# A change to a kernel

A Trainium2 kernel in raw Bass. Each change is traced through the code before it is run; then its result is given, and at the end why.

## The inputs

From the reference program:

~~~python
D_MODEL = 1024
BATCH = 1
SEQ = 512
DEPTH = 1
DEC_BATCH = 8
DEC_SEQ = 1
PAST_LEN = 4096
PAGE_SIZE = 128
N_META = 16
MLA_HEADS = 8
Q_LORA = 384
KV_LORA = 256
NOPE_DIM = 64
ROPE_DIM = 32
V_DIM = 64
ROPE_THETA = 10000.0
Q_BLOCK = 128
RET_HEADS = 4
RET_DK = 128
RET_DV = 128
RET_CHUNK = 128
D_FF = 2816
CONV_W = 3
LN_EPS = 1e-5
RMS_EPS = 1e-6
ALPHA = (2 * DEPTH) ** 0.25
BETA = (8 * DEPTH) ** -0.25
IN_SIZES = (Q_LORA, KV_LORA, ROPE_DIM, RET_HEADS * RET_DK, RET_HEADS * RET_DK, RET_HEADS * RET_DV, RET_HEADS * RET_DV, D_MODEL, D_MODEL)
N_IN = Q_LORA + KV_LORA + ROPE_DIM + 2 * RET_HEADS * RET_DK + 2 * RET_HEADS * RET_DV + 2 * D_MODEL
kernel_name = 'mla_retention_convffn_hybrid_step'
~~~

The reference program's inputs, by name, type and shape:

~~~text
x_prompt: float32 [1, 512, 1024]
x_sample: float32 [8, 1, 1024]
cache_kv_latent: float32 [1, 320, 128, 256]
cache_k_rope: float32 [1, 320, 128, 32]
state_retention: float32 [1, 8, 4, 128, 128]
state_ffn_conv: float32 [1, 8, 2, 2816]
page_table: int32 [8, 32]
meta_tokens: float32 [16, 1024]
ln0_g: float32 [1024]
ln0_b: float32 [1024]
w_in: float32 [1, 1024, 4768]
q_norm_g: float32 [1, 384]
kv_norm_g: float32 [1, 256]
w_uq: float32 [1, 384, 8, 96]
w_uk: float32 [1, 256, 8, 64]
w_uv: float32 [1, 256, 8, 64]
ret_gn_g: float32 [1, 512]
w_attn_out: float32 [1, 512, 1024]
w_ret_out: float32 [1, 512, 1024]
w_o: float32 [1, 1024, 1024]
ln1_g: float32 [1, 1024]
ln1_b: float32 [1, 1024]
w_ffn_in: float32 [1, 1024, 5632]
conv_w: float32 [1, 3, 2816]
conv_b: float32 [1, 2816]
w_ffn_out: float32 [1, 2816, 1024]
ln2_g: float32 [1, 1024]
ln2_b: float32 [1, 1024]
~~~

## The kernel

This version passes the check below. Parts that the changes do not touch are left out, as marked.

~~~python
from contextlib import ExitStack, contextmanager
import numpy as np
import concourse.bass as bass
from concourse import mybir
ALU = mybir.AluOpType
ACT = mybir.ActivationFunctionType
F32 = mybir.dt.float32
F32R = mybir.dt.float32r
I32 = mybir.dt.int32
AX = mybir.AxisListType.X
P = 128
D = 1024
KT = D // P
SEQ, META, DEC = 512, 16, 8
COLS = DEC + META + SEQ
HALF = COLS // 2
T0 = DEC + META
NT = 5
# ... lines 19 to 22 left out
DFF = 2816
FT = DFF // P
# ... lines 25 to 36 left out
def tile_cols(t):
    return (0, T0) if t == 0 else (T0 + P * (t - 1), P)
# ... lines 39 to 83 left out
class Count:
    def __init__(self, sem, step=1, start=0):
        self.sem, self.step, self.n, self.term, self.inside = sem, step, start, 0, False
    def add(self, k=1):
        assert not k or not Count.looping or self.inside, f"not declared in the loop: {self.sem}"
        self.n += k
    def after(self, k=1):
        self.add(k)
        assert self.n > 0, f"a wait against zero: {self.sem}"
        return self.term + self.n * self.step
    looping = False
# ... lines 95 to 100 left out
        Count.looping = True
        yield i
        Count.looping = False
# ... lines 104 to 108 left out
def build(nc, ins, outs):
    ctx = ExitStack()
    with ctx:
        consts = {k: nc.inline_tensor(v, name=k + "_const") for k, v in shape_constants().items()}
# ... lines 113 to 123 left out
        XH = fixed("x_hi", [P, KT, COLS], F32R)
        XL = fixed("x_lo", [P, KT, COLS], F32R)
# ... lines 126 to 132 left out
        SQ = fixed("square_consts", [P, 5, P])
        SMALL = fixed("small_consts", [P, 66])
        VT = fixed("vectors_T", [P, 9])
        CV = fixed("conv_T", [P, 88])
        PV = fixed("conv_prev_T", [P, FT, 2 * DEC])
# ... lines 138 to 140 left out
        EPS = fixed("eps", [P, 2])
        STAT = fixed("stats", [P, NT, 2, 6])
        MV = fixed("mean_var", [P, NT, 2])
        SDV = fixed("std", [P, NT])
        RSV = fixed("rstd", [P, NT])
# ... lines 146 to 156 left out
            return nc.alloc_sbuf_tensor_at(name, shape, dt, offset=base + arena + off)
        def plan(start, *items):
            got, off = [], start
            for name, shape, *dt in items:
                got.append(at(name, off, shape, *dt))
# ... lines 162 to 170 stand in the diff
            ("rk", [P, COLS]), ("rv", [P, COLS]), ("rg", [P, COLS]), ("rot_swap", [P, COLS]),
            ("rot_tmp", [P, COLS]), ("rq_dec", [P, 4, P]), ("k_dec", [P, NT, P]), ("v_tok", [P, NT, P]),
            ("k_tok0", [P, P]), ("v_blocks", [P, DEC, P]), ("inner", [P, 4, P]), ("inner0", [P, T0]),
            ("states", [P, NT, P]), ("state_s", [P, DEC, P]), ("o_T", [P, COLS]), ("o_cent", [P, COLS]),
            ("o_sq", [P, COLS]), ("o_rstd", [P, COLS]))
        (CTOK, QN, CNT, MR, KRT, KRO, UQ, UK, TQ, QT, KTB, VB, UKT, SG), e2 = plan(
# ... lines 177 to 181 left out
        (QSQ, RIN), _ = plan(e2, ("lat_sq", [P, 3, COLS]), ("lat_rms", [P, COLS]))
        (EX, SD, PTS), e3 = plan(e2, ("probs", [P, 2, 528]), ("diag", [P, 2, P]), ("probs_T", [P, 2, NT, P]))
        (PGC,), _ = plan(0, ("pages_c", [P, 2, NPAGES, KVL]))
        (CTX, QAB, UV), _ = plan(e3, ("c_tok0", [T0, KVL]), ("q_abs", [P, 2, DEC, HEADS]), ("w_uv", [P, 2, 512]))
        assert PGC.shape[2] * KVL * 4 == 32768
        (PGR, SCB, PB, QRB, SSM, OL, SPART, OPART, QNW, QRW), e4 = plan(
# ... lines 188 to 203 left out
        XS = at("x_sum_T", 84000, [P, KT, COLS])
# ... lines 205 to 214 left out
        PS = ctx.enter_context(nc.psum_tensor("PS", [P, 8, 512], F32))
        def pair(p, lo=0, hi=P):
# ... lines 217 to 219 left out
        def head_space(hh, lo, n, rows=P):
# ... lines 221 to 223 left out
        xT_scr = nc.dram_tensor("x_T_scratch", (P, KT, COLS), F32, kind="Internal").ap()
        g_scr = nc.dram_tensor("gate_scratch", (2, KT, P, COLS), F32, kind="Internal").ap()
        s_free = [sem(f"psum_free{p}") for p in range(4)]
        s_fa = [sem(f"psum_full_for_act{p}") for p in range(4)]
        s_fd = [sem(f"psum_full_for_dve{p}") for p in range(4)]
        s_act, s_dve, s_pool = sem("act_own_order"), sem("dve_own_order"), sem("pool_own_order")
        s_win = [sem(f"weights_landed{j}") for j in range(2)]
        s_whi, s_wsplit, s_done = sem("weights_hi"), sem("weights_split"), sem("slot_done")
        s_x = [sem(f"x_landed{t}") for t in range(NT)]
        names = ("consts_landed consts2_landed vectors_T_ready stats_ready std_ready x_gained x_scaled "
                 "x_normed ln_turned x_hi_ready x_split x_tok_stored swap_ready k_feat q_feat g_ready "
                 "head_done sn_ready state_landed state_stored inner_ready tok_ready ot_ready sq_ready "
                 "sd_ready final_state_stored lat_sq lat_sd lat_normed tok_out_ready out_stored "
                 "head_w_landed proj_done q_heads_ready uk_T_ready scores_full nmax_ready exp_ready "
                 "probs_ready probs_turned probs_back attn_done gate_full gate_stored0 gate_stored1 "
                 "kr_landed idx_in gate_free0 gate_free1 idx_ready rope_pages0 rope_pages1 rope_turned "
                 "rope_back chunk_turned odd_turned ct_act ct_dve pair_scored q_staged parts_back "
# ... lines 241 to 247 stand in the diff
            sem(n)
        s_pg = [[sem(f"pages_landed{j}_{c}") for c in range(NCH)] for j in range(2)]
        S = sems
        w_in = ins["w_in"][0].rearrange("(k p) n -> p k n", p=P)
        w_ffi = ins["w_ffn_in"][0].rearrange("(k p) n -> p k n", p=P)
        w_ffo = ins["w_ffn_out"][0].rearrange("(k p) n -> p k n", p=P)
        w_ao = ins["w_attn_out"][0].rearrange("(k p) n -> p k n", p=P)
        w_ro = ins["w_ret_out"][0].rearrange("(k p) n -> p k n", p=P)
        w_o = ins["w_o"][0].rearrange("(k p) n -> p k n", p=P)
        w_uq = ins["w_uq"][0].rearrange("(k p) h n -> p k h n", p=P)
        w_uk = ins["w_uk"][0].rearrange("(k p) h n -> p k (h n)", p=P)
        w_uv = ins["w_uv"][0].rearrange("(k p) h n -> p k (h n)", p=P)
# ... lines 260 to 270 left out
        COL_A, COL_B = slice(0, T0 + 2 * P), slice(T0 + 2 * P, COLS)
# ... lines 272 to 276 left out
        def evac_cols(t):
            c0, r = tile_cols(t)
            return slice(c0, c0 + r), r
# ... lines 280 to 283 left out
        def _(sp):
# ... lines 285 to 288 left out
            def slot(par, parts, first=False):
                if not first:
                    sp.wait_ge(raw_free.sem, raw_free.after())
                for dst, src in parts:
                    sp.dma_start(dst, src).then_inc(s_win[par], 16)
            def cols_slot(n, w, c0, c1, nk=8, k0=0, first=False):
                par = buf(n)
                slot(par, [(RAW[:, par, 0:nk, 0:P], w[:, k0:k0 + nk, bass.ds(c0, P)]),
# ... lines 297 to 319 stand in the diff
            sp.dma_start(HC[:], consts["ret_head"].ap()).then_inc(c2, 16)
            sp.dma_start(SMALL[:], consts["small"].ap()).then_inc(c2, 16)
            sp.dma_start(CN[:].rearrange("p a b -> p (a b)"),
                         ins["state_ffn_conv"][0].rearrange("b j f -> (b j) f")).then_inc(c2, 16)
            for q in range(4):
                sp.dma_start(PTI[q:P:4, :], ins["page_table"].rearrange("b j -> j b"),
                             allow_slow_non_contiguous=True).then_inc(c2, 16)
            st_dram = ins["state_retention"][0].rearrange("b h k v -> k b h v")
# ... lines 328 to 331 left out
            def state_store(h):
                sp.wait_ge(inner.sem, inner.after())
                sp.dma_start(outs[4][0, 0, bass.ds(h, 1)].rearrange("h k v -> k (h v)"), RS[:, NT - 1, :]
                             ).then_inc(S["final_state_stored"], 16)
                sp.wait_ge(sn.sem, sn.after())
                sp.dma_start(sto_dram[:, :, bass.ds(h, 1), :].rearrange("k b h v -> k b (h v)"), ST[:]
# ... lines 338 to 344 stand in the diff
                cols_slot(0, w_in, i * P + (OFF_RK + P), i * P + (OFF_RV + P))
                cols_slot(1, w_in, i * P + (OFF_RQ + P), i * P + (OFF_RG + P))
                state_store(i)
                sp.wait_ge(ot.sem, ot.after())
# ... lines 349 to 361 left out
            sp.dma_start(MR[64:P, :], consts["mla_rope"].ap()).then_inc(S["idx_in"], 16)
            sp.dma_start(UV[:], w_uv).then_inc(S["idx_in"], 16)
            def head_weights(p):
                hw = S["head_w_landed"]
                for hh in range(2):
                    src = w_uq[:, :, bass.ds(p * 2 + hh, 1), :].rearrange("p k h n -> p k (h n)")
                    sp.dma_start(UQ[:, :, hh, 0:QD_], src[:, :, 0:QD_]).then_inc(hw, 16)
                    sp.dma_start(UQ[:, :, hh, QD_:QD_ + 16], src[:, :, QD_ - 16:QD_]).then_inc(hw, 16)
                    sp.dma_start(UQ[:, :, hh, QD_ + 16:P], src[:, :, NOPE:NOPE + 16]).then_inc(hw, 16)
# ... lines 371 to 373 left out
            def store(dst, src):
                sp.dma_start(dst, src).then_inc(S["out_stored"], 16)
# ... lines 376 to 408 left out
            sp.wait_ge(s_done, N_MERGE + 6)
# ... lines 410 to 413 left out
            for j, name in enumerate(("ln1_g", "ln1_b")):
                sp.dma_start(GB1[:, j, :], ins[name][0].partition_broadcast(P)).then_inc(S["gb_landed"], 16)
# ... lines 416 to 420 left out
            for part, nf in enumerate(FFN_TILES):
# ... lines 422 to 430 left out
                if part == 0:
                    sp.wait_ge(S["x_normed"], 2 * NT)
                    for j, name in enumerate(("ln2_g", "ln2_b")):
                        sp.dma_start(GB2[:, j, :], ins[name][0].partition_broadcast(P)).then_inc(S["gb_landed"], 16)
# ... lines 435 to 439 left out
            for b in range(DEC):
                k, r = divmod(b, 4)
                store(outs[9][0, b, 1].rearrange("(f p) -> f p", p=P), CST[r:4 * FT:4, 1 + k, :])
            y_out = Count(S["x_normed"], start=2 * NT)
# ... lines 444 to 451 left out
        def _(pool):
            chain = Count(S["pool_own_order"])
            turned = Count(S["ln_turned"])
            scaled, gb = Count(S["x_scaled"]), Count(S["gb_landed"], 16)
            def norm_end(x, t, bias):
                r = tile_cols(t)[1]
# ... lines 458 to 469 stand in the diff
                nc.gpsimd.tensor_copy(
                    IDB[:, par, :], IDX[:, bass.ds(b, 1), :].rearrange("p b c -> p (b c)")).then_inc(chain.sem, 1)
                pool.wait_ge(chain.sem, chain.after())
            def chunk(par, c):
# ... lines 474 to 497 left out
            with loop(pool, 3, {chain: 2, s_full: 2, weighed: 2 * NCH}) as i:
                for par in range(2):
                    pool.wait_ge(s_full.sem, s_full.after())
                    rows_of(par, i * 2 + (2 + par))
                    pool.sem_inc(S["go_on"])
                    rope_page(par)
                    for c in range(NCH):
                        pool.wait_ge(weighed.sem, weighed.after())
                        pool.sem_inc(S["go_on"])
                        chunk(par, c)
            pool.wait_ge(gb.sem, gb.after(4))
            for t in range(NT):
                norm_end(YK, t, GB2)
        @block.scalar
        def _(act):
            chain = Count(S["act_own_order"])
            landed = [Count(s_win[j], 16) for j in range(2)]
            reuse = Count(s_done)
            done = Count(s_done)
            fa = [Count(s_fa[p]) for p in range(4)]
            def hi(n, nk=8, first=False):
                par = buf(n)
                act.wait_ge(landed[par].sem, landed[par].after(2))
# ... lines 521 to 528 stand in the diff
                nc.scalar.activation(SDV[0:r, t:t + 1], MV[0:r, t, 1:2], ACT.Sqrt, bias=EPS[0:r, 0:1]
                                     ).then_inc(S["std_ready"], 1)
# ... lines 531 to 554 stand in the diff
                    ins_ = nc.scalar.activation(two(SW[lo:lo + 64, :]), pair(0, 64 - lo, 128 - lo), ACT.Copy,
                                                scale=scale)
                ins_.then_inc(S["swap_ready"], 1)
            def centred():
                act.wait_ge(fa[2].sem, fa[2].after())
                nc.scalar.activation(two(OC[:]), pair(2), ACT.Copy)
                nc.scalar.activation(two(OSQ[:]), pair(2), ACT.Square).then_inc(S["sq_ready"], 1)
            def deviation():
                act.wait_ge(fa[3].sem, fa[3].after())
                nc.scalar.activation(two(ORS[:]), pair(3), ACT.Sqrt, bias=EPS[:, 0:1]).then_inc(S["sd_ready"], 1)
            def ret_head(prev, n_next):
                if prev:
                    hi(1)
                act.wait_ge(fa[0].sem, fa[0].after())
                if prev:
# ... lines 570 to 572 left out
                nc.scalar.activation(two(RV[:]), pair(1), ACT.Copy).then_inc(s_free[1], 1)
# ... lines 574 to 598 left out
            nc.scalar.activation(two(QN[:, 0, :]), pair(0), ACT.Copy).then_inc(s_free[0], 1)
            act.wait_ge(done.sem, done.after())
            nc.scalar.activation(two(QN[:, 1, :]), pair(1), ACT.Copy).then_inc(s_free[1], 1)
            act.wait_ge(fa[0].sem, fa[0].after())
            nc.scalar.activation(two(QN[:, 2, :]), pair(0), ACT.Copy).then_inc(chain.sem, 1)
# ... lines 604 to 612 left out
            nc.scalar.activation(two(CNT[:, 0, :]), pair(0), ACT.Copy).then_inc(s_free[0], 1)
            act.wait_ge(done.sem, done.after())
            nc.scalar.activation(two(CNT[:, 1, :]), pair(1), ACT.Copy).then_inc(chain.sem, 1)
# ... lines 616 to 624 left out
            act.sem_inc(S["gate_stored0"], 16)
            act.sem_inc(S["gate_stored1"], 16)
# ... lines 627 to 696 left out
            def exp_sample(par):
                act.wait_ge(shifted.sem, shifted.after())
                nc.scalar.activation(PB[:, par, 0:33], SCB[:, par], ACT.Exp, scale=SCALE).then_inc(S["exp_s"], 1)
            def parts_back(a):
                act.wait_ge(scored.sem, scored.after())
                nc.scalar.activation(SPART[:, a, :], PS[:, 4 + a, :], ACT.Copy).then_inc(S["parts_back"], 1)
            def rope_back(par, half, bank):
                act.wait_ge(rope_t.sem, rope_t.after())
                nc.scalar.activation(RTT[:, par, 4 * half:4 * half + 4, :].rearrange("p c s -> p (c s)"),
                                     PS[:, bank, :], ACT.Copy).then_inc(S["rope_back"], 1)
            def ret_hi():
                act.wait_ge(S["pv_chunk"], (DEC - 2) * NCH + 5)
                nc.scalar.activation(BH[:], BT[:], ACT.Copy).then_inc(S["ab_hi"], 1)
# ... lines 710 to 734 left out
            hi(N_MERGE + 2, 4)
            act.wait_ge(S["a_done"], 1)
            nc.scalar.activation(AH[:], AT[:], ACT.Copy).then_inc(S["ab_hi"], 1)
            hi(N_MERGE + 3, 4)
            m_added = Count(S["m_added"])
            def merged_hi(jj):
                act.wait_ge(m_added.sem, m_added.after())
                nc.scalar.activation(MH[:, 2 * jj:2 * jj + 2, :], GWA[:], ACT.Copy, scale=0.5).then_inc(S["m_hi"], 1)
            hi(N_MERGE + 4, 4)
            merged_hi(0)
            hi(N_MERGE + 5, 4)
            merged_hi(1)
            hi(N_MERGE + 6, 4)
            hi(N_MERGE + 7, 4)
            hi(N_O)
# ... lines 750 to 760 stand in the diff
                for j in range(2):
                    last = nc.scalar.activation(XH[:, 4 * j:4 * j + 4, cols], PS[:, 5 + 2 * j, :].rearrange(
                        "p (k c) -> p k c", c=P)[:, :, 0:r], ACT.Copy)
                last.then_inc(S["x_hi_ready"], 1)
            def hi_behind(n, tiles):
                act.wait_ge(S["o_full"], tiles)
                reuse.add(-1)
                hi(n)
            hi_behind(N_O + 2, 2)
            hi_behind(N_O + 3, 4)
            deviation_of(0)
            hi_behind(N_OB, 10)
            deviation_of(1)
            row_hi(0)
            hi_behind(N_OB + 1, 12)
            deviation_of(2)
# ... lines 777 to 787 left out
            def conv_start(m, f):
# ... lines 789 to 793 left out
                nc.scalar.activation(AB[:, m, 2 + HALF - DEC:], PS[:, 2 * m + 1, 0:HALF], ACT.Copy).then_inc(chain.sem, 1)
# ... lines 795 to 797 left out
                nc.scalar.activation(css(f), PS[:, 2 * m, 0:DEC].rearrange("p (k r) -> p k r", k=2),
                                     ACT.Copy).then_inc(s_free[m], 1)
                act.wait_ge(chain.sem, chain.after(0))
                nc.scalar.activation(ACC[:, m, DEC:], AB[:, m, 0:META + SEQ], ACT.Identity,
                                     scale=CV[:, bass.ds(f, 1)], bias=CV[:, bass.ds(f + 3 * FT, 1)])
# ... lines 803 to 805 left out
            for part, nf in enumerate(FFN_TILES):
                f0 = sum(FFN_TILES[:part])
                def ffn_in_pair(i, next_a, next_b):
# ... lines 809 to 814 left out
                    for m in range(2):
                        act.wait_ge(h_ready.sem, h_ready.after())
                        nc.scalar.activation(FH[:, bass.ds(i * 2 + m, 1), :].rearrange("p a c -> p (a c)"), HF[:, m],
                                             ACT.Copy).then_inc(S["h_hi"], 1)
# ... lines 819 to 828 left out
                def out_cols(jj, hi_a, hi_b):
                    act.wait_ge(done.sem, done.after())
                    hi_a()
                    if not last:
                        act.wait_ge(fa[0].sem, fa[0].after())
                        nc.scalar.activation(two(TT[:, bass.ds(jj * 2, 1), :].rearrange("p a c -> p (a c)")), pair(0),
                                             ACT.Copy).then_inc(s_free[0], 1)
                    act.wait_ge(done.sem, done.after())
                    if not last:
                        nc.scalar.activation(two(TT[:, bass.ds(jj * 2 + 1, 1), :].rearrange("p a c -> p (a c)")),
                                             pair(1), ACT.Copy).then_inc(s_free[1], 1)
# ... lines 840 to 852 left out
        def _(dve):
            chain = Count(S["dve_own_order"])
            whi = Count(s_whi)
            fd = [Count(s_fd[p]) for p in range(4)]
            done = Count(s_done)
            V = nc.vector
            def lo(n, nk=8):
                par = buf(n)
                dve.wait_ge(whi.sem, whi.after())
                V.tensor_tensor(WL[:, par, 0:nk], RAW[:, par, 0:nk], WH[:, par, 0:nk].bitcast(F32), ALU.subtract
                                ).then_inc(s_wsplit, 1)
            def lo_quarter(n, q):
                par, k = buf(n), slice(2 * q, 2 * q + 2)
                if q == 0:
                    dve.wait_ge(whi.sem, whi.after())
                last = V.tensor_tensor(WL[:, par, k], RAW[:, par, k], WH[:, par, k].bitcast(F32), ALU.subtract)
                if q == 3:
                    last.then_inc(s_wsplit, 1)
            std, x_hi = Count(S["std_ready"]), Count(S["x_hi_ready"])
            def norm_begin(x, t, gain):
                r = tile_cols(t)[1]
                for j in range(2):
                    V.bn_stats(STAT[0:r, t, j, :], x[0:r, t, 512 * j:512 * j + 512]).then_inc(chain.sem, 1)
                    chain.add()
                dve.wait_ge(chain.sem, chain.after(0))
                V.bn_aggr(MV[0:r, t, :], STAT[0:r, t, :, :].rearrange("p a b -> p (a b)")).then_inc(S["stats_ready"], 1)
                dve.wait_ge(stats.sem, stats.after())
                V.scalar_tensor_tensor(x[0:r, t, :], x[0:r, t, :], MV[0:r, t, 0:1], gain[0:r, 0, :], ALU.subtract,
                                       ALU.mult).then_inc(chain.sem, 1)
# ... lines 882 to 916 stand in the diff
            c2 = Count(S["consts2_landed"], 16)
            dve.wait_ge(c2.sem, c2.after(8))
            def rotate(dst, scale, s_out):
                dve.wait_ge(swap_ready.sem, swap_ready.after())
                V.tensor_tensor(TP[:], SW[:], RR[:, 1, :], ALU.mult)
                V.scalar_tensor_tensor(two(dst), pair(0), scale, two(RR[:, 0, :]), ALU.mult, ALU.mult).then_inc(chain.sem, 1)
                dve.wait_ge(chain.sem, chain.after())
                V.tensor_tensor(dst, dst, TP[:], ALU.add).then_inc(s_out, 1)
# ... lines 925 to 927 left out
            def outputs_back(h):
                dve.wait_ge(fd[3].sem, fd[3].after())
                V.tensor_copy(OT[:, DEC:T0], PS[:, 7, DEC:T0])
                V.tensor_copy(OT[:, T0:], PS[:, 6, :])
                dve.wait_ge(fd[2].sem, fd[2].after())
                dve.wait_ge(state_landed.sem, state_landed.after())
                V.scalar_tensor_tensor(ST[:].rearrange("p (a b) v -> p a (b v)", a=2),
                                       ST[:].rearrange("p (a b) v -> p a (b v)", a=2), head_const(h, C_G1, 1),
                                       PS[:, 4:6, :], ALU.mult, ALU.add).then_inc(S["sn_ready"], 1)
            def sample_back():
                dve.wait_ge(fd[3].sem, fd[3].after())
                V.tensor_copy(OT[:, 0:DEC], PS[:, 6, 0:DEC]).then_inc(S["ot_ready"], 1)
            def readout(h):
                dve.wait_ge(sd_ready.sem, sd_ready.after())
                dve.wait_ge(g_ready.sem, g_ready.after())
                V.reciprocal(ORS[:], ORS[:]).then_inc(chain.sem, 1)
                dve.wait_ge(chain.sem, chain.after())
                V.tensor_tensor(OC[:], OC[:], ORS[:], ALU.mult).then_inc(chain.sem, 1)
# ... lines 946 to 950 left out
            def ret_head(h, prev):
# ... lines 952 to 962 left out
                dve.wait_ge(fd[2].sem, fd[2].after())
# ... lines 964 to 966 left out
                dve.wait_ge(fd[3].sem, fd[3].after())
# ... lines 968 to 974 left out
                dve.wait_ge(fd[2].sem, fd[2].after())
                dve.wait_ge(fd[3].sem, fd[3].after())
# ... lines 977 to 998 left out
            V.tensor_scalar(IDX[:, :, NCH], PTI[:], 4.0, SMALL[:, 24:25], ALU.mult, ALU.add).then_inc(chain.sem, 1)
# ... lines 1000 to 1011 left out
            def rotated(p, j):
                dve.wait_ge(chain.sem, chain.after(0))
                V.tensor_tensor(two(TQ[R0, 0, :]), pair(p, 96, 128), two(MR[R1, :]), ALU.mult)
                V.tensor_tensor(two(TQ[R0, 1, :]), pair(p, 64, 96), two(MR[R0, :]), ALU.mult).then_inc(chain.sem, 1)
                dve.wait_ge(chain.sem, chain.after())
            rotated(1, 0)
            for j in range(2):
                V.tensor_tensor(KTB[R0, j, :], TQ[R0, 0, :], TQ[R0, 1, :], ALU.add).then_inc(chain.sem, 1)
# ... lines 1020 to 1022 left out
            V.tensor_tensor(KRT[0:32, :], TQ[R0, 0, :], TQ[R0, 1, :], ALU.add).then_inc(s_free[1], 1)
# ... lines 1024 to 1214 left out
            merge_full = Count(S["merge_full"])
# ... lines 1216 to 1272 left out
            o_full = Count(S["o_full"])
# ... lines 1274 to 1278 left out
            row_full = Count(S["row_full"])
# ... lines 1280 to 1300 left out
                V.scalar_tensor_tensor(y, y, RSV[0:r, t:t + 1], GB1[0:r, 1, :], ALU.mult, ALU.add).then_inc(S["x_normed"], 1)
# ... lines 1302 to 1349 left out
            def residual(t):
                p = t % 2
                r = tile_cols(t)[1]
                dve.wait_ge(fd[p].sem, fd[p].after())
# ... lines 1354 to 1357 left out
            first, gelu, h_hi = Count(S["conv_first"]), Count(S["gelu_done"]), Count(S["h_hi"])
            def conv(m, f):
                dve.wait_ge(first.sem, first.after())
                V.scalar_tensor_tensor(ACC[:, m, DEC:], AB[:, m, 1:1 + META + SEQ],
                                       CV[:, bass.ds(f + FT, 1)], ACC[:, m, DEC:], ALU.mult, ALU.add).then_inc(chain.sem, 1)
                chain.add()
                V.scalar_tensor_tensor(
                    ACC[:, m, 0:DEC], PV[:, bass.ds(f, 1), 1:2 * DEC:2].rearrange("p a c -> p (a c)"),
                    CV[:, bass.ds(f + FT, 1)], ACC[:, m, 0:DEC], ALU.mult, ALU.add).then_inc(chain.sem, 1)
# ... lines 1367 to 1369 left out
                V.scalar_tensor_tensor(
                    ACC[:, m, 0:DEC].rearrange("p (k r) -> p k r", k=2), css(f), CV[:, bass.ds(f + 2 * FT, 1)],
                    ACC[:, m, 0:DEC].rearrange("p (k r) -> p k r", k=2), ALU.mult, ALU.add).then_inc(S["conv_acc"], 1)
            for part, nf in enumerate(FFN_TILES):
# ... lines 1374 to 1377 left out
                def ffn_in_pair(i, next_a, next_b, skip):
# ... lines 1379 to 1381 left out
                    for m in range(2):
                        if m == 0:
                            dve.wait_ge(fd[2].sem, fd[2].after())
# ... lines 1385 to 1387 left out
                        V.tensor_tensor(two(HF[:, m]), two(GL[:, m]), pair(2 + m), ALU.mult).then_inc(S["h_ready"], 1)
                    for m in range(2):
                        dve.wait_ge(h_hi.sem, h_hi.after())
                        fm = bass.ds(i * 2 + m, 1)
                        V.tensor_tensor(FL[:, fm, :].rearrange("p a c -> p (a c)"), HF[:, m],
                                        FH[:, fm, :].rearrange("p a c -> p (a c)").bitcast(F32), ALU.subtract
                                        ).then_inc(s_free[2 + m], 1)
# ... lines 1395 to 1400 left out
                def out_cols(jj, lo_a, lo_b):
                    lo_a()
                    if last_part:
                        tt = TT[:, bass.ds(jj * 2, 2), :]
                        for m in range(2):
                            if m == 0:
                                dve.wait_ge(fd[0].sem, fd[0].after())
# ... lines 1408 to 1410 left out
                            V.tensor_tensor(two(t_), two(t_), pair(m), ALU.add).then_inc(s_free[m], 1)
# ... lines 1412 to 1421 left out
            dve.wait_ge(fd[3].sem, fd[3].after())
            V.tensor_copy(CST[0:2 * FT, 0, :], PS[0:2 * FT, 6, 0:P]).then_inc(S["cst_ready"], 1)
            for k in range(2):
                V.tensor_copy(CST[0:4 * FT, 1 + k, :], PS[0:4 * FT, 7, k * P:(k + 1) * P]).then_inc(S["cst_ready"], 1)
            dve.wait_ge(S["x_normed"], 2 * NT)
# ... lines 1427 to 1432 left out
        def _(pe):
            T = nc.tensor
            free = [Count(s_free[p]) for p in range(4)]
            split = Count(s_wsplit)
            def tile(par, m, nk, xh, xl, k0, p, done=None, start=True, stop=True, halves=(0, 1), ks=None):
                for k in ks or range(nk):
                    for w, xs in ((WH, (xh, xl)), (WL, (xh,))):
                        for j, x in enumerate(xs):
                            for half in halves:
                                bank = 2 * p + half
                                last = T.matmul(PS[:, bank, 0:HALF], w[:, par, k, m * P:(m + 1) * P],
                                                x[:, k0 + k, half * HALF:(half + 1) * HALF],
                                                start=start and k == 0 and w is WH and j == 0,
                                                stop=stop and k == nk - 1 and w is WL)
                if done is not None:
                    last.then_inc(done, 1)
            def small(p, lhs, rhs, done):
                for half in range(2):
                    for i, (a, b) in enumerate(zip(lhs, rhs)):
# ... lines 1452 to 1465 stand in the diff
                    pe.wait_ge(taken.sem, taken.after())
                c, r = evac_cols(t)
                for k in range(KT):
                    last = T.transpose(PS[0:r, 2 * (t % 2) + k // 4, (k % 4) * P:(k % 4 + 1) * P], TT[:, k, c],
                                       IDENT)
                last.then_inc(s_fd[t % 2], 1)
            pe.sem_inc(s_free[0], 1)
            pe.sem_inc(s_free[1], 1)
            pe.sem_inc(s_free[2], 1)
# ... lines 1475 to 1500 stand in the diff
            def outputs():
                pe.wait_ge(inner.sem, inner.after())
                for t in range(1, NT):
                    out = PS[:, 6, P * (t - 1):P * t]
                    T.matmul(out, VTOK[:, t, :], INT[:, t - 1, :], start=True, stop=False)
                    T.matmul(out, RS[:, t - 1, :], RQD[:, t - 1, :], start=False, stop=True)
                T.matmul(PS[:, 7, 0:T0], VTOK[0:T0, 0, :], IN0[0:T0, :], start=True, stop=True).then_inc(s_fd[3], 1)
# ... lines 1508 to 1510 left out
                last.then_inc(s_fd[2], 1)
            def sample_out():
# ... lines 1513 to 1515 left out
                last.then_inc(s_fd[3], 1)
            def centre():
                pe.wait_ge(ot.sem, ot.after())
                small(2, [CENTRE], [OT], s_fa[2])
            def variance():
# ... lines 1521 to 1539 stand in the diff
                if prev:
                    variance()
                tile(1, 0, 8, XH, XL, 0, 0, s_fa[0], ks=range(4, 8))
                if not prev:
                    pe.wait_ge(free[2].sem, free[2].after())
                pe.wait_ge(free[1].sem, free[1].after())
                for t in range(1, NT):
                    c, _ = evac_cols(t)
                    T.transpose(PS[:, 4, P * (t - 1):P * t], RK[:, c], IDENT)
                    last = T.transpose(PS[:, 5, P * (t - 1):P * t], RV[:, c], IDENT)
                last.then_inc(s_fd[2], 1)
                if prev:
                    pe.wait_ge(sd.sem, sd.after())
                else:
                    pe.wait_ge(free[3].sem, free[3].after())
                T.transpose(PS[0:T0, 6, 0:P], RK[:, 0:T0], IDENT)
                T.transpose(PS[0:T0, 6, P:2 * P], RV[:, 0:T0], IDENT).then_inc(s_fd[3], 1)
# ... lines 1557 to 1559 left out
                for t in range(1, NT):
                    c, _ = evac_cols(t)
                    T.matmul(PS[:, 4, P * (t - 1):P * t], RK[:, c], RQ[:, c], start=True, stop=True)
                    last = T.matmul(PS[:, 5, P * (t - 1):P * t], KDEC[:, t, :], VTOK[:, t, :], start=True, stop=True)
                last.then_inc(s_fd[2], 1)
                T.matmul(PS[0:T0, 6, 0:T0], RK[:, 0:T0], RQ[:, 0:T0], start=True, stop=True)
                T.matmul(PS[:, 6, P:2 * P], KDEC[0:T0, 0, :], VTOK[0:T0, 0, :], start=True, stop=True
                         ).then_inc(s_fd[3], 1)
# ... lines 1568 to 1578 left out
            pe.wait_ge(split.sem, split.after())
            tile(0, 0, 8, XH, XL, 0, 0, s_fa[0])
            tile(0, 1, 8, XH, XL, 0, 1, s_done)
            pe.wait_ge(split.sem, split.after())
            pe.wait_ge(free[0].sem, free[0].after())
            tile(1, 0, 8, XH, XL, 0, 0, s_fa[0])
            pe.wait_ge(free[1].sem, free[1].after())
# ... lines 1586 to 1588 left out
            pe.wait_ge(split.sem, split.after())
            tile(0, 0, 8, XH, XL, 0, 0, s_fa[0])
            pe.wait_ge(free[1].sem, free[1].after())
# ... lines 1592 to 1596 left out
            for t in range(1, NT):
                c, _ = evac_cols(t)
# ... lines 1599 to 1601 left out
            last.then_inc(s_fd[2], 1)
            for j in range(2):
                T.transpose(PS[0:T0, 6, j * P:(j + 1) * P], CNT[:, j, 0:T0], IDENT)
            for t in range(1, NT):
                c, _ = evac_cols(t)
                T.transpose(PS[:, 7, ROPE * (t - 1):ROPE * t], KRT[0:ROPE, c], IDENT[0:ROPE, 0:ROPE])
            T.transpose(PS[0:T0, 7, P:P + ROPE], KRT[0:ROPE, 0:T0], IDENT[0:ROPE, 0:ROPE]).then_inc(s_fd[3], 1)
            tok_out = Count(S["tok_out_ready"])
            pe.wait_ge(free[0].sem, free[0].after())
            pe.sem_inc(S["gate_free0"], 1)
            pe.sem_inc(S["gate_free1"], 1)
# ... lines 1613 to 1615 left out
            def gate(g, k_range=range(8)):
                half = g % 2
                if 0 in k_range:
                    if g % 4 == 0:
                        pe.wait_ge(split.sem, split.after())
# ... lines 1621 to 1628 left out
                if 7 in k_range:
                    last.then_inc(s_done if g % 4 == 3 else S["gate_full"], 1)
# ... lines 1631 to 1641 left out
            def turn_probs(s):
                t, hh = divmod(s, 2)
                pe.wait_ge(probs.sem, probs.after())
                pe.sem_inc(S["go_on"])
# ... lines 1646 to 2020 left out
def kernel(**inputs):
# ... lines 2022 to 2026 left out
    arrays, ins, outs = {}, {}, []
    for name in _INS:
        a = _np.ascontiguousarray(inputs[name])
        arrays[f"in_{name}_dram"] = a
        ins[name] = nc.dram_tensor(f"in_{name}_dram", a.shape, _mybir.dt.from_np(a.dtype), kind="ExternalInput").ap()
    for i, shape in enumerate(_OUTS):
        outs.append(nc.dram_tensor(f"out_{i}_dram", shape, _mybir.dt.float32, kind="ExternalOutput").ap())
# ... lines 2034 to 2036 left out
~~~

## The check

Each version is built for the chip and then run in the instruction-level simulator with its race detector on. The run must end, and the outputs must be finite and agree with the reference within bounds. A version can fail by a data race, a semaphore race, a deadlock, NaN or inf, wrong values, a read of memory that it has not written, or a refusal by the build. The simulator fills memory that was never written with NaN and refuses most reads of bytes that still belong to an earlier tile.

## Change 1, to the kernel above

~~~diff
--- before.py
+++ after.py
@@ -162,9 +162,9 @@
                 off += -(-int(np.prod(shape[1:])) * 4 // 32) * 32
             return got, off
         IDENT, ONES, MEAN, CENTRE, CAUSAL = (SQ[:, j, :] for j in range(5))
-        (XK, GB0), e0 = plan(0, ("x_tok", [P, NT, D]), ("ln0_gb", [P, 2, D]))
+        (XK,), e0 = plan(0, ("x_tok", [P, NT, D]))
         e0 = max(e0, 32768)
-        (VR, CN), _ = plan(e0 + 21760, ("vec_rows", [P, 2, P]), ("conv_rows", [16, 2, 1408]))
+        (VR, CN, LN0), _ = plan(e0 + 21760, ("vec_rows", [P, 2, P]), ("conv_rows", [16, 2, 1408]), ("ln0_T", [P, 2 * KT]))
         (RR, HC, RQ, RK, RV, RG, SW, TP, RQD, KDEC, VTOK, KTOK0, VBLK, INT, IN0, RS, ST, OT, OC, OSQ,
          ORS), e1 = plan(
             e0, ("ret_rope", [P, 2, COLS]), ("ret_head", [P, RH, 2 * P + T0 + 8]), ("rq", [P, COLS]),
@@ -241,7 +241,7 @@
                  "o_parts lat_turned s_full s_bank_free mx_ready mx_turned dg_ready "
                  "mx_spread shifted exp_s sum_ready sum_spread rs_ready pv_chunk pv_full olat_ready "
                  "a_s_full a_done ab_hi ab_split gates_back0 gates_back1 gates_back2 gates_back3 m_added m_hi m_split y_back x_summed "
-                 "merge_full merge_taken o_full o_taken row_full row_taken "
+                 "ln0_ready x_feat conv_turned conv_taken merge_full merge_taken o_full o_taken row_full row_taken "
                  "back_taken gb_landed gain0_landed bias0_landed conv_first conv_acc gelu_done h_ready "
                  "h_hi cst_ready go_on rows_zeroed qrb_ready").split()
         for n in names:
@@ -297,23 +297,11 @@
                            (RAW[:, par, 0:nk, P:2 * P], w[:, k0:k0 + nk, bass.ds(c1, P)])], first)
             sp.dma_start(XK[0:DEC, 0, :], ins["x_sample"][:, 0, :]).then_inc(s_x[0], 16)
             sp.dma_start(XK[DEC:T0, 0, :], ins["meta_tokens"]).then_inc(s_x[0], 16)
-            sp.dma_start(GB0[:, 0, :], ins["ln0_g"].partition_broadcast(P)).then_inc(S["gain0_landed"], 16)
-            for t in range(1, NT):
+            for t in range(1, 3):
                 sp.dma_start(XK[:, t, :], ins["x_prompt"][0, P * (t - 1):P * t, :]).then_inc(s_x[t], 16)
-                if t == 1:
-                    sp.dma_start(GB0[:, 1, :], ins["ln0_b"].partition_broadcast(P)).then_inc(S["bias0_landed"], 16)
-            sp.dma_start(SQ[:], consts["square"].ap()).then_inc(S["consts_landed"], 16)
-            row = 0
-            for name, k in (("q_norm_g", 3), ("kv_norm_g", 2), ("ret_gn_g", 4)):
-                sp.dma_start(VR[row:row + k, 0, :], ins[name][0].rearrange("(k p) -> k p", p=P)
-                             ).then_inc(S["consts_landed"], 16)
-                row += k
-            for j in range(3):
-                sp.dma_start(VR[j * FT:(j + 1) * FT, 1, :],
-                             ins["conv_w"][0, j].rearrange("(k p) -> k p", p=P)).then_inc(S["consts_landed"], 16)
-            sp.dma_start(VR[3 * FT:4 * FT, 1, :],
-                         ins["conv_b"][0].rearrange("(k p) -> k p", p=P)).then_inc(S["consts_landed"], 16)
             cols_slot(0, w_in, OFF_RK, OFF_RV, first=True)
+            for t in range(3, NT):
+                sp.dma_start(XK[:, t, :], ins["x_prompt"][0, P * (t - 1):P * t, :]).then_inc(s_x[t], 16)
             cols_slot(1, w_in, OFF_RQ, OFF_RG, first=True)
             c2 = S["consts2_landed"]
             sp.dma_start(RR[:], consts["ret_rope"].ap()).then_inc(c2, 16)
@@ -338,7 +326,7 @@
                              ).then_inc(S["state_stored"], 16)
                 sp.wait_ge(state_stored.sem, state_stored.after())
             state_load(0)
-            sp.wait_ge(S["x_summed"], 1)
+            sp.wait_ge(S["x_feat"], 5)
             sp.dma_start(xT_scr, XS[:]).then_inc(S["x_tok_stored"], 16)
             ot = Count(S["ot_ready"])
             with loop(sp, RH - 1, {raw_free: 2, ot: 1, inner: 1, sn: 1, state_stored: 1}) as i:
@@ -458,12 +446,6 @@
                 pool.wait_ge(scaled.sem, scaled.after())
                 nc.gpsimd.tensor_tensor(x[0:r, t, :], x[0:r, t, :], bias[0:r, 1, :], ALU.add
                                         ).then_inc(S["x_normed"], 1)
-            pool.wait_ge(S["bias0_landed"], 16)
-            for t in range(NT):
-                norm_end(XK, t, GB0)
-            pool.wait_ge(turned.sem, turned.after(NT))
-            pool.wait_ge(S["x_split"], NT)
-            nc.gpsimd.tensor_tensor(XS[:], XH[:].bitcast(F32), XL[:].bitcast(F32), ALU.add).then_inc(S["x_summed"], 1)
             lat_rows = ins["cache_kv_latent"][0].rearrange("n (q r) c -> (n q) (r c)", q=32)
             rope_rows = ins["cache_k_rope"][0].rearrange("n (q r) c -> (n q) (r c)", q=4)
             def rows_of(par, b):
@@ -521,8 +503,25 @@
                 if not first:
                     act.wait_ge(reuse.sem, reuse.after())
                 nc.scalar.activation(WH[:, par, 0:nk], RAW[:, par, 0:nk], ACT.Copy).then_inc(s_whi, 1)
+            act.dma_start(SQ[:], consts["square"].ap()).then_inc(S["consts_landed"], 16)
+            row = 0
+            for name, k in (("q_norm_g", 3), ("kv_norm_g", 2), ("ret_gn_g", 4), ("ln0_g", 8), ("ln0_b", 8)):
+                rows_in = ins[name] if k == 8 else ins[name][0]
+                act.dma_start(VR[row:row + k, 0, :], rows_in.rearrange("(k p) -> k p", p=P)
+                              ).then_inc(S["consts_landed"], 16)
+                row += k
+            for j in range(3):
+                act.dma_start(VR[j * FT:(j + 1) * FT, 1, :],
+                              ins["conv_w"][0, j].rearrange("(k p) -> k p", p=P)).then_inc(S["consts_landed"], 16)
+            act.dma_start(VR[3 * FT:4 * FT, 1, :],
+                          ins["conv_b"][0].rearrange("(k p) -> k p", p=P)).then_inc(S["consts_landed"], 16)
             stats, turned = Count(S["stats_ready"]), Count(S["ln_turned"])
             gained = Count(S["x_gained"])
+            def deviation_of(t):
+                r = tile_cols(t)[1]
+                act.wait_ge(stats.sem, stats.after())
+                nc.scalar.activation(SDV[0:r, t:t + 1], MV[0:r, t, 1:2], ACT.Sqrt, bias=EPS[0:r, 0:1]
+                                     ).then_inc(S["std_ready"], 1)
             def scale_rows(x, t):
                 r = tile_cols(t)[1]
                 act.wait_ge(stats.sem, stats.after())
@@ -531,24 +530,37 @@
                 act.wait_ge(gained.sem, gained.after())
                 nc.scalar.activation(x[0:r, t, :], x[0:r, t, :], ACT.Identity, scale=RSV[0:r, t:t + 1]
                                      ).then_inc(S["x_scaled"], 1)
-            def turned_hi(t):
-                act.wait_ge(turned.sem, turned.after())
-                cols, r = evac_cols(t)
-                bank = 4 + 2 * (t % 2)
-                nc.scalar.activation(XH[:, :, cols], PS[:, bank:bank + 2, :].rearrange(
-                    "p a (k c) -> p (a k) c", c=P)[:, :, 0:r], ACT.Copy).then_inc(S["x_hi_ready"], 1)
-            def norm_to_features(x, early_hi=None):
-                for t in range(NT):
-                    scale_rows(x, t)
-                    if t >= 2:
-                        turned_hi(t - 2)
-                    if t == 3 and early_hi:
-                        hi(0, first=True)
-                turned_hi(NT - 2)
-                if early_hi:
-                    hi(1, first=True)
-                turned_hi(NT - 1)
-            norm_to_features(XK, True)
+            def feat(ks, t0, t1):
+                cols = slice(tile_cols(t0)[0], sum(tile_cols(t1)))
+                for k in ks:
+                    src = PS[:, 4 + k // 2, 256 * (k % 2):256 * (k % 2) + 256] if t0 else PS[:, 2, T0 * k:T0 * (k + 1)]
+                    last = nc.scalar.activation(XS[:, k, cols], src, ACT.Identity, scale=LN0[:, k:k + 1],
+                                                bias=LN0[:, KT + k:KT + k + 1])
+                last.then_inc(S["x_feat"], 1)
+            def feat_hi(k0, cols):
+                act.wait_ge(feats.sem, feats.after())
+                nc.scalar.activation(XH[:, k0:k0 + 4, cols], XS[:, k0:k0 + 4, cols], ACT.Copy).then_inc(S["x_hi_ready"], 1)
+            feats = Count(S["x_feat"], start=1)
+            deviation_of(0)
+            deviation_of(1)
+            act.wait_ge(S["ln0_ready"], 1)
+            act.wait_ge(turned.sem, turned.after())
+            feat(range(KT), 0, 0)
+            deviation_of(2)
+            hi(0, first=True)
+            act.wait_ge(turned.sem, turned.after(2))
+            feat(range(4), 1, 2)
+            feat_hi(0, COL_A)
+            feat(range(4, KT), 1, 2)
+            feat_hi(4, COL_A)
+            deviation_of(3)
+            deviation_of(4)
+            hi(1, first=True)
+            act.wait_ge(turned.sem, turned.after(2))
+            feat(range(4), 3, 4)
+            feat_hi(0, COL_B)
+            feat(range(4, KT), 3, 4)
+            feat_hi(4, COL_B)
             k_feat, q_feat, head_done = Count(S["k_feat"]), Count(S["q_feat"]), Count(S["head_done"])
             def swap(scale):
                 for lo in (0, 64):
@@ -750,11 +762,6 @@
             merged_hi(2)
             hi(N_O + 1)
             merged_hi(3)
-            def deviation_of(t):
-                r = tile_cols(t)[1]
-                act.wait_ge(stats.sem, stats.after())
-                nc.scalar.activation(SDV[0:r, t:t + 1], MV[0:r, t, 1:2], ACT.Sqrt, bias=EPS[0:r, 0:1]
-                                     ).then_inc(S["std_ready"], 1)
             def row_hi(t):
                 act.wait_ge(turned.sem, turned.after())
                 cols, r = evac_cols(t)
@@ -882,35 +889,53 @@
                 chain.add()
                 dve.wait_ge(std.sem, std.after())
                 V.reciprocal(RSV[0:r, t:t + 1], SDV[0:r, t:t + 1]).then_inc(S["x_gained"], 1)
-            def turned_lo(t):
-                c, r = evac_cols(t)
-                bank = 4 + 2 * (t % 2)
-                dve.wait_ge(x_hi.sem, x_hi.after())
-                V.tensor_tensor(XL[:, :, c], PS[:, bank:bank + 2, :].rearrange(
-                    "p a (k c) -> p (a k) c", c=P)[:, :, 0:r], XH[:, :, c].bitcast(F32), ALU.subtract
-                                ).then_inc(S["x_split"], 1)
             stats, gb = Count(S["stats_ready"]), Count(S["gb_landed"], 16)
             V.memset(EPS[:, 0:1], LN_EPS)
             V.memset(EPS[:, 1:2], RMS_EPS)
-            for t in range(NT):
-                dve.wait_ge(s_x[t], 32 if t == 0 else 16)
-                if t == 0:
-                    dve.wait_ge(S["gain0_landed"], 16)
-                norm_begin(XK, t, GB0)
-                if t >= 3:
-                    turned_lo(t - 3)
-            lo(0)
-            turned_lo(NT - 3)
-            turned_lo(NT - 2)
+            def x_stats(t):
+                r = tile_cols(t)[1]
+                dve.wait_ge(s_x[t], 16 if t else 32)
+                for j in range(2):
+                    V.bn_stats(STAT[0:r, t, j, :], XK[0:r, t, 512 * j:512 * j + 512]).then_inc(chain.sem, 1)
+                    chain.add()
+                dve.wait_ge(chain.sem, chain.after(0))
+                V.bn_aggr(MV[0:r, t, :], STAT[0:r, t, :, :].rearrange("p a b -> p (a b)")).then_inc(S["stats_ready"], 1)
+                stats.add()
+            def x_norm(t):
+                r = tile_cols(t)[1]
+                dve.wait_ge(std.sem, std.after())
+                V.reciprocal(RSV[0:r, t:t + 1], SDV[0:r, t:t + 1]).then_inc(chain.sem, 1)
+                dve.wait_ge(chain.sem, chain.after())
+                V.tensor_scalar(XK[0:r, t, :], XK[0:r, t, :], MV[0:r, t, 0:1], RSV[0:r, t:t + 1], ALU.subtract, ALU.mult
+                                ).then_inc(S["x_normed"], 1)
+            def feat_lo(k0, cols):
+                dve.wait_ge(x_hi.sem, x_hi.after())
+                V.tensor_tensor(XL[:, k0:k0 + 4, cols], XS[:, k0:k0 + 4, cols], XH[:, k0:k0 + 4, cols].bitcast(F32),
+                                ALU.subtract).then_inc(S["x_split"], 1)
+            x_stats(0)
+            x_stats(1)
+            x_norm(0)
             dve.wait_ge(fd[0].sem, fd[0].after())
+            V.tensor_copy(LN0[:], PS[:, 0, 9:9 + 2 * KT]).then_inc(S["ln0_ready"], 1)
+            x_stats(2)
+            x_norm(1)
             V.tensor_copy(CV[:], PS[:, 1, 0:4 * FT])
             V.tensor_copy(VT[:], PS[:, 0, 0:9]).then_inc(S["vectors_T_ready"], 1)
-            turned_lo(NT - 1)
-            lo(1)
+            x_norm(2)
+            lo(0)
+            x_stats(3)
+            feat_lo(0, COL_A)
+            x_norm(3)
+            feat_lo(4, COL_A)
+            x_stats(4)
+            x_norm(4)
+            feat_lo(0, COL_B)
+            feat_lo(4, COL_B)
             vt = Count(S["vectors_T_ready"])
             dve.wait_ge(vt.sem, vt.after())
-            dve.wait_ge(fd[1].sem, fd[1].after())
-            V.tensor_copy(PV[:].rearrange("p f c -> p (f c)"), PS[:, 2, 0:2 * DEC * FT]).then_inc(s_free[1], 1)
+            dve.wait_ge(S["conv_turned"], 1)
+            V.tensor_copy(PV[:].rearrange("p f c -> p (f c)"), PS[:, 3, 0:2 * DEC * FT]).then_inc(S["conv_taken"], 1)
+            lo(1)
             swap_ready, q_feat = Count(S["swap_ready"]), Count(S["q_feat"])
             state_landed, sd_ready, g_ready = Count(S["state_landed"], 16), Count(S["sd_ready"]), Count(S["g_ready"])
             final_stored = Count(S["final_state_stored"], 16)
@@ -1452,14 +1477,13 @@
                         last = T.matmul(PS[:, 2 * p + half, 0:HALF], a, b[:, half * HALF:(half + 1) * HALF],
                                         start=i == 0, stop=i == len(lhs) - 1)
                 last.then_inc(done, 1)
-            def forward(x, t):
-                if t >= 2:
-                    pe.wait_ge(x_split.sem, x_split.after())
+            def x_forward(t):
                 pe.wait_ge(normed.sem, normed.after())
                 r = tile_cols(t)[1]
                 for k in range(KT):
-                    last = T.transpose(PS[:, 4 + 2 * (t % 2) + k // 4, (k % 4) * P:(k % 4) * P + r],
-                                       x[0:r, t, k * P:(k + 1) * P], IDENT[0:r, 0:r])
+                    out = PS[:, 4 + k // 2, 256 * (k % 2) + P * ((t - 1) % 2):256 * (k % 2) + P * ((t - 1) % 2) + P]
+                    last = T.transpose(out if t else PS[:, 2, T0 * k:T0 * (k + 1)], XK[0:r, t, k * P:(k + 1) * P],
+                                       IDENT[0:r, 0:r])
                 last.then_inc(S["ln_turned"], 1)
             def backward(t):
                 if t >= 2:
@@ -1475,26 +1499,34 @@
             pe.sem_inc(s_free[3], 1)
             x_split, normed, taken = Count(S["x_split"]), Count(S["x_normed"]), Count(S["back_taken"])
             c1, c2 = Count(S["consts_landed"], 16), Count(S["consts2_landed"], 16)
-            pe.wait_ge(c1.sem, c1.after(8))
-            pe.wait_ge(free[0].sem, free[0].after())
-            T.transpose(PS[:, 0, 0:9], VR[0:9, 0, :], IDENT[0:9, 0:9])
+            pe.wait_ge(c1.sem, c1.after(10))
+            T.transpose(PS[:, 0, 0:9 + 2 * KT], VR[0:9 + 2 * KT, 0, :], IDENT[0:9 + 2 * KT, 0:9 + 2 * KT])
             T.transpose(PS[:, 1, 0:4 * FT], VR[0:4 * FT, 1, :], IDENT[0:4 * FT, 0:4 * FT]).then_inc(s_fd[0], 1)
-            pe.wait_ge(free[2].sem, free[2].after())
-            pe.wait_ge(free[3].sem, free[3].after())
-            for t in range(NT):
-                forward(XK, t)
-            pe.wait_ge(x_split.sem, x_split.after(2))
-            pe.sem_inc(s_free[2], 1)
-            pe.sem_inc(s_free[3], 1)
-            vt = Count(S["vectors_T_ready"])
-            pe.wait_ge(vt.sem, vt.after())
-            pe.sem_inc(s_free[0], 1)
-            pe.wait_ge(c2.sem, c2.after(8))
-            pe.wait_ge(free[1].sem, free[1].after())
-            rows = CN[:].rearrange("p a b -> p (a b)")
-            for f in range(FT):
-                last = T.transpose(PS[:, 2, 16 * f:16 * f + 16], rows[:, f * P:(f + 1) * P], IDENT[0:16, 0:16])
-            last.then_inc(s_fd[1], 1)
+            for t in range(3):
+                x_forward(t)
+            def first_slot():
+                pe.wait_ge(split.sem, split.after())
+                pe.wait_ge(S["vectors_T_ready"], 1)
+                pe.wait_ge(x_split.sem, x_split.after())
+                tile(0, 0, 8, XH, XL, 0, 0, halves=(0,), ks=range(4))
+                pe.wait_ge(x_split.sem, x_split.after())
+                tile(0, 0, 8, XH, XL, 0, 0, halves=(0,), ks=range(4, 8))
+                pe.wait_ge(S["x_feat"], 3)
+                x_forward(3)
+                tile(0, 1, 8, XH, XL, 0, 1, halves=(0,), ks=range(4))
+                x_forward(4)
+                tile(0, 1, 8, XH, XL, 0, 1, halves=(0,), ks=range(4, 8))
+                pe.wait_ge(c2.sem, c2.after(8))
+                rows = CN[:].rearrange("p a b -> p (a b)")
+                for f in range(FT):
+                    last = T.transpose(PS[:, 3, 16 * f:16 * f + 16], rows[:, f * P:(f + 1) * P], IDENT[0:16, 0:16])
+                last.then_inc(S["conv_turned"], 1)
+                pe.wait_ge(x_split.sem, x_split.after())
+                tile(0, 0, 8, XH, XL, 0, 0, halves=(1,), ks=range(4))
+                pe.wait_ge(x_split.sem, x_split.after())
+                tile(0, 0, 8, XH, XL, 0, 0, s_fa[0], halves=(1,), ks=range(4, 8))
+                pe.wait_ge(S["conv_taken"], 1)
+                tile(0, 1, 8, XH, XL, 0, 1, s_done, halves=(1,))
             k_feat, q_feat, g_ready = Count(S["k_feat"]), Count(S["q_feat"]), Count(S["g_ready"])
             inner, sn, ot = Count(S["inner_ready"]), Count(S["sn_ready"]), Count(S["ot_ready"])
             sq, sd, tok = Count(S["sq_ready"]), Count(S["sd_ready"]), Count(S["tok_ready"])
@@ -1521,19 +1553,18 @@
                 pe.wait_ge(sq.sem, sq.after())
                 small(3, [MEAN], [OSQ], s_fa[3])
             def ret_head(prev):
-                pe.wait_ge(split.sem, split.after())
-                if not prev:
-                    pe.wait_ge(free[0].sem, free[0].after())
-                tile(0, 0, 8, XH, XL, 0, 0, s_fa[0])
-                if prev:
+                if prev:
+                    pe.wait_ge(split.sem, split.after())
+                    tile(0, 0, 8, XH, XL, 0, 0, s_fa[0])
                     outputs()
                     pe.wait_ge(g_ready.sem, g_ready.after())
-                else:
-                    pe.wait_ge(free[1].sem, free[1].after())
-                tile(0, 1, 8, XH, XL, 0, 1, s_done)
-                if prev:
+                    tile(0, 1, 8, XH, XL, 0, 1, s_done)
                     sample_out()
                     centre()
+                else:
+                    pe.wait_ge(free[0].sem, free[0].after())
+                    pe.wait_ge(free[1].sem, free[1].after())
+                    first_slot()
                 pe.wait_ge(split.sem, split.after())
                 pe.wait_ge(k_feat.sem, k_feat.after())
                 tile(1, 0, 8, XH, XL, 0, 0, ks=range(4))
~~~

### Trace

1. The hunks, in order.
 - Plan: GB0 dropped, LN0 `[P, 16]` added behind CN.
 - Names: `ln0_ready x_feat conv_turned conv_taken` added.
 - SP: constants leave this queue; x tiles 3 and 4 load after slot 0. The xT_scr store now waits `x_feat >= 5`.
 - Pool: LN0 bias adds and the XS sum removed.
 - ACT: ten constant DMAs, `feat` (PSUM to XS), `feat_hi` (XS to XH), `deviation_of` moved up.
 - DVE: `x_stats`, `x_norm`, `feat_lo`; the LN0 copy; PV now from bank 3.
 - PE: `x_forward` into bank 2 and banks 4-7; `first_slot`; several `free` waits and `s_free` increments removed.

2. Space. XK takes 20480 bytes, so `max(e0, 32768)` leaves e0 = 32768. From e0, RR 4288, HC 4608 and six buffers of 2144 make 21760, so VR starts where RQD starts. VR takes 1024, CN 11264 and LN0 64, so LN0 is at relative 12288-12352. RQD 2048, KDEC 2560, VTOK 2560, KTOK0 512 and VBLK 4096 reach 11776, so LN0 lies inside INT. Can INT be written while ACT reads LN0? DVE's last `feat_lo` waits x_hi 4, behind `feats` 5, which every `feat` precedes. The retention intermediates come later on DVE. The ORS buffer ends at 83680 and XS starts at 84000, so early XS writes touch none of them.

3. Constants. SQ, five vectors, three conv_w rows and conv_b make ten DMAs, matching `c1.after(10)` = 160. VR rows are 3+2+4+8+8 = 25 = 9 + 2*KT. The transpose is [25,128] to [128,25] with a 25x25 identity. `ins["ln0_g"]` was broadcast unindexed before, so splitting it as 8x128 fits. LN0 columns 0-7 are gain and 8-15 bias, as `LN0[:, k:k + 1]` and `LN0[:, KT + k:KT + k + 1]` read them. The Trainium skill's DMA engine page makes plain DMAs from ACT legal and makes only the full count a completion; 160 is the full count.

4. Statistics. `x_stats` increments chain twice and adds two, then waits before `bn_aggr`. `x_norm` waits std_ready, which ACT raises after stats_ready, so MV is landed. RSV is waited through chain before its use as a scalar, as the Vector engine page requires. Two fp32 `[P,1]` scalars in one `tensor_scalar` are legal. EPS is set on DVE ahead of the waited bn work.

5. Column ranges. `feat(...,0,0)` covers 0:24; tiles 1-2 give 24:280 (256 wide); tiles 3-4 give 280:536. COL_A is 0:280 and COL_B 280:536. Half 0 of `tile` reads 0:268, inside COL_A; half 1 reads 268:536, which also needs COL_B. Source widths: 24 in bank 2 at `T0*k`, and 256 at `256*(k%2)` in bank 4+k//2. `x_forward` puts t=1,3 at offset 0 and t=2,4 at 128. All match.

6. Does a start flag clear another group? `start and k == 0` fires once per bank, at k=0. Bank 0 is filled over ks 0-3 then 4-7; the calls between banks go to 4-7, 2 and 3. Bank 2 is complete before the conv transposes fill bank 3. No open group is cleared.

7. PSUM reuse.
 - Bank 0: read by the LN0 and VT copies. PE waits vectors_T_ready, raised by VT, the last of the copies on DVE; CV (bank 1) precedes it too.
 - Bank 2: ACT's `feat` for tile 0. PE writes it in slot column 1 only after `x_feat >= 3`.
 - Banks 4-7: x_forward(3) follows the same wait, which covers feat 0 and both A halves. The RK/RV transposes follow x_split 4, which covers x_feat 5.
 - Bank 3: the PV copy, then `conv_taken` before half 1 of slot column 1.
 Each engine pair on one bank is separated by a semaphore, as the PSUM page requires.

8. Deadlock? ACT: dev0, dev1, ln0_ready, turned 1, feat0, dev2, hi(0), turned 3, four A steps, dev3, dev4, hi(1), turned 5, four B steps. DVE: stats0, stats1, norm0 (std 1), fd[0], LN0, stats2, norm1 (std 2), CV, VT, norm2 (std 3). PE runs the constant transposes and x_forward(0..2) as normed reaches 1, 2, 3. dev2 needs stats 3, already issued before norm1, so norm2 proceeds. lo(0) needs hi(0), whose first call has no reuse wait.

9. The middle. stats3 precedes feat_lo(0,A), which needs x_hi 1, reachable with turned 3. norm3 needs std 4; ACT reaches dev3 after both A casts, which need nothing from DVE. feat_lo(4,A), stats4, norm4 (std 5) follow. PE waits split 1, x_split 1 and 2, x_feat 3, then normed 4 and 5. norm4 needs nothing from PE after turned 3, so there is no cycle.

10. The end. turned 5 comes from x_forward(4), before PE's c2 wait; the eight c2 DMAs do not depend on this work. DVE's B parts need x_hi 3 and 4. PE raises conv_turned before x_split 3. DVE then copies PV, raises conv_taken and runs lo(1). PE needs conv_taken before lo(1)'s split. It closes.

11. Totals carried on.
 - ln_turned 5, stats_ready 5, std_ready 5 and x_normed 5 equal the old counts, so `2 * NT` still holds.
 - x_hi_ready and x_split fall from 5 to 4, with four DVE and four PE waits. Later Count waits follow; any absolute wait on them in unprinted lines cannot be seen.
 - x_gained and x_scaled lose 5 on both producer and consumer sides; Pool's `scaled` now starts with LN2.
 - s_free[0..3] and s_fd[1] each lose one increment and one wait: free[0] and free[1] are first waited just before `first_slot`, free[2] and free[3] later in `ret_head`, all at 1.

12. Overlays of the inputs. CN is read by PE until conv_turned, which DVE waits before writing KDEC or VTOK. VR reads end at s_fd[0]. XK is normalised in place after its own stats are waited, and PE waits normed for each tile.

13. Pool. Its LN0 gating is gone, so it reaches its page work at once. What it waits before the first `rows_of` is left out. IDX is written by DVE far after the old XS sum, so that sum could not have ordered it. The verdict does not rest on those lines.

14. XS. The store waits `x_feat >= 5`, when all k and columns are written. feat_hi waits 2, 3, 4, 5 through `start=1`, each naming exactly the writes it reads. XL = XS - XH keeps the split sum equal to the stored value.

15. Weighing. No fault is found in the printed lines. The riskiest new access is the slot 0 product in bank 2 over ACT's tile 0 source, closed by `pe.wait_ge(S["x_feat"], 3)`. Remaining doubt lies in unprinted absolute waits. The forecast is a pass.

Verdict before the run: it passes the check (chance of passing: 88 in 100).

### Result

The version passed the check. It also gave the right result on a Trainium2 chip.

## Why change 1 passed

A near version failed with a data race:

~~~text
RaceCondition: Single-core race (core 0)
READ(rv_84) without proper synchronization with prior op WRITE(rv_84) which is Activation instruction #48, but this READ is only synchronized with Activation instructions through #47.
Prior Instruction I-886 : ACT Activation wait:S[slot_done]>=1 out=[dt.float32@rv_84_set:[[536, 128], [1, 536]]] in=[dt.float32@PS_set+1024:[[4096, 128], [512, 2], [1, 268]], 0, 1, 0] func=ActivationFunctionType.Copy  update:S[psum_free1]++1
[cut]
~~~

From that version to this one:

~~~diff
--- before.py
+++ after.py
@@ -1564,4 +1564,5 @@
                 else:
                     pe.wait_ge(free[0].sem, free[0].after())
+                    pe.wait_ge(free[1].sem, free[1].after())
                     first_slot()
                 pe.wait_ge(split.sem, split.after())
~~~

The easiest break is the `s_free[1]` count. The old start had two increments, `pe.sem_inc(s_free[1], 1)` and the one on the PV copy, and two PE waits. The change drops the PV increment (it becomes `conv_taken`) and the wait before the conv transposes. One wait remains to absorb PE's own initial 1: `pe.wait_ge(free[1].sem, free[1].after())` before `first_slot()`. It orders almost nothing in itself, but it moves the Python count, so the later wait before the RK/RV transposes asks for 2. ACT's copy of `pair(1)` into RV supplies that second increment.

The near version lacks exactly this line. Its later wait then asks for 1, already met by PE's own increment. The message fits: the unsynchronised prior write is the ACT Copy into `rv_84` that waits `slot_done>=1` and updates `psum_free1`. The printed text is cut before the reader; likely it is `T.transpose(PS[:, 5, P * (t - 1):P * t], RV[:, c], IDENT)`. The deciding rule comes from `Count.after` in the code: it returns `self.term + self.n * self.step`, which for `free[1]` here (step 1, start 0, before any loop) is the number of earlier `after` calls plus this one. The race itself comes from the message.

The trace in hindsight. The forecast was right. Step 11 decided it: it pairs each lost `s_free` increment with a lost wait and places the first `free[1]` wait before `first_slot` at 1. It does not carry on to the next wait at 2, which protects RV, and step 15 names a bank 2 access as riskiest instead. Step 11 left open absolute waits on `x_hi_ready` and `x_split`, and step 13 left open what Pool waits before `rows_of`; both rest on left-out lines, and the passing run settles them for the simulator. The correct chip result was reported separately.

To carry over. When a change removes an increment and a wait on a counted semaphore, recount every later wait by hand: a wait that seems redundant may be what makes the next one ask for the producer's increment rather than an initial credit.
